# A change to a kernel

A Trainium2 kernel in raw Bass. Each change is traced through the code before it is run; then its result is given, and at the end why.

## The inputs

From the reference program:

~~~python
D_MODEL = 1024
BATCH = 1
SEQ = 512
DEPTH = 1
D_MIX = D_MODEL
N_MIXERS = 4
GROUP_W = D_MIX // N_MIXERS
HEAD_DIM = 64
N_HEADS_G = GROUP_W // HEAD_DIM
SSD_STATE = 128
SSD_CONV = 4
SSD_CHUNK = 128
RWKV_DECAY_LORA = 32
RWKV_A_LORA = 32
RWKV_GATE_LORA = 64
RWKV_GN_EPS = 64e-5
GLA_DK = GROUP_W // 2
GLA_HEAD_K = GLA_DK // N_HEADS_G
GLA_GATE_LORA = 16
GLA_GATE_TAU = 16.0
GLA_CHUNK = 64
MLSTM_CONV = 4
MLSTM_CHUNK = 64
N_EXPERTS = 32
TOP_K = 4
D_EXPERT = D_MODEL
SWIGLU_LIMIT = 7.0
SWIGLU_ALPHA = 1.702
EXPERT_BLOCK = 128
PLE_DIM = 256
DEEPNORM_ALPHA = (2 * DEPTH) ** 0.25
DEEPNORM_BETA = (8 * DEPTH) ** -0.25
LN_EPS = 1e-5
NORM_EPS = 1e-5
SSD_SPLITS = (GROUP_W, GROUP_W, SSD_STATE, SSD_STATE, N_HEADS_G)
RWKV_SPLITS = (GROUP_W, GROUP_W, GROUP_W, RWKV_DECAY_LORA, RWKV_A_LORA, RWKV_GATE_LORA)
GLA_SPLITS = (GLA_DK, GLA_DK, GROUP_W, GLA_GATE_LORA, GROUP_W)
MLSTM_SPLITS = (GROUP_W, GROUP_W, GROUP_W, N_HEADS_G, N_HEADS_G, GROUP_W)
DEPTH_2 = 2
def setup_inputs(seed=0):
    out = dict(first_inputs(seed))
    for name, value in second_inputs(seed + 1).items():
        if name != "x":
            out[name + "_2"] = value
    return out
def setup_inputs(seed=0):
    import zlib
    import numpy as np
    out = dict(_drawn_inputs(seed))
    spreads = {}
    factors = {'mlstm_i_b': 8.0,
     'da_lambda_2': 3.295,
     'da_norm_g_2': 21.443,
     'hg_lb_fwd_2': 8.0,
     'hg_lb_bwd_2': 8.0,
     'hg_norm_g_2': 29.585,
     'conv_b_2': 6.618,
     'mem_2': 3.163,
     'w_mem_kv_2': 3.192}
    for name, (base, spread) in spreads.items():
        noise = np.random.default_rng([zlib.crc32(name.encode()), seed]).standard_normal(out[name].shape)
        drawn = base * np.exp(spread * noise) if base else spread * noise
        out[name] = __import__('jax').numpy.asarray(drawn.astype(out[name].dtype))
    for name, factor in factors.items():
        out[name] = (out[name] * factor).astype(out[name].dtype)
    return out
~~~

## The kernel

This version passes the check below. Parts that the changes do not touch are left out, as marked.

~~~python
from contextlib import ExitStack, contextmanager
import numpy as np
import concourse.bass as bass
from concourse import mybir
F32 = mybir.dt.float32
I32 = mybir.dt.int32
F32R = mybir.dt.float32r
ALU = mybir.AluOpType
ACT = mybir.ActivationFunctionType
AX = mybir.AxisListType
P = 128
S = 512
NT = S // P
D = 1024
DT = D // P
# ... lines 16 to 18 left out
FT = FF // P
# ... lines 20 to 46 left out
def constants():
# ... lines 48 to 59 left out
    quad = (s // 4 == t // 4) & (s <= t)
# ... lines 61 to 136 left out
def stage(nc, *names):
    with ExitStack() as ctx:
        sems = [ctx.enter_context(nc.semaphore(n)) for n in names]
# ... lines 140 to 144 left out
def lasting(nc, *names):
    with ExitStack() as ctx:
        sems = [ctx.enter_context(nc.semaphore(n)) for n in names]
# ... lines 148 to 160 left out
    def all(self):
        self.eng.wait_ge(self.sem, self.n)
# ... lines 163 to 169 stand in the diff
    def ps(self, ctx, name, shape):
        self.made += 1
        return ctx.enter_context(self.nc.psum_tensor(f"{name}_{self.made}", shape, F32))
    def c(self, name, rows=P, part=None, width=P, base=0):
        held, (o, n) = (self.const, CONST[name]) if name in CONST else (self.first, FIRST[name])
        if part is not None:
            o, n = o + part * width, width
        return held[base:rows, o:o + n]
# ... lines 178 to 180 left out
def load(K, pairs):
    nc = K.nc
    with stage(nc, "loaded") as (block, loaded):
        @block.sync
        def _(sp):
            for dst, src in pairs:
                sp.dma_start(dst, src).then_inc(loaded, 16)
            sp.wait_ge(loaded, 16 * len(pairs))
SLOT = [2 * (h % 2) + h // 2 for h in range(H)]
def split(K, x, high, low):
    nc = K.nc
    with stage(nc, "high_ready", "low_ready") as (block, high_ready, low_ready):
        @block.scalar
        def _(act):
            for k in range(x.shape[1]):
                nc.scalar.activation(high[:, k, :], x[:, k, :], ACT.Copy).then_inc(high_ready, 1)
        @block.vector
        def _(dve):
            for k in range(x.shape[1]):
                dve.wait_ge(high_ready, k + 1)
                nc.vector.tensor_tensor(low[:, k, :], x[:, k, :], high[:, k, :], ALU.subtract).then_inc(low_ready, 1)
def project(K, w, n_tiles, kt, high, low, n, out, residual=None, alpha=1.0, ring=4):
# ... lines 203 to 205 left out
    with ExitStack() as ctx:
        raw = K.sb(ctx, "w_raw", [P, ring, kt * P])
        wh = K.sb(ctx, "w_high", [P, ring, kt * P], F32R)
        wl = K.sb(ctx, "w_low", [P, ring, kt * P], F32R)
        acc = K.ps(ctx, "acc", [P, ring, 512])
        with stage(nc, *[f"loaded{r}" for r in range(ring)], "high_ready", "low_ready", "product", "taken") as (block, *sems):
            loaded, (high_ready, low_ready, product, taken) = sems[:ring], sems[ring:]
            @block.sync
            def _(sp):
                for r in range(ring):
                    sp.dma_start(raw[:, r, :], w[r]).then_inc(loaded[r], 16)
                if rounds > 1:
                    with sp.Fori(1, rounds) as i:
                        for r in range(ring):
                            sp.wait_ge(low_ready, (i - 1) * ring + (r + 1))
                            sp.dma_start(raw[:, r, :], w[bass.ds(i * ring + r, 1), :, :].rearrange("a p k -> (a p) k")).then_inc(loaded[r], 16)
            @block.scalar
            def _(act):
                def round_of(i, first):
                    for r in range(ring):
# ... lines 226 to 228 left out
                        nc.scalar.activation(wh[:, r, :], raw[:, r, :], ACT.Copy).then_inc(high_ready, 1)
# ... lines 230 to 234 left out
            def _(dve):
# ... lines 236 to 244 left out
                def round_of(i, first):
                    for r in range(ring):
                        dve.wait_ge(high_ready, i * ring + (r + 1))
                        nc.vector.tensor_tensor(wl[:, r, :], raw[:, r, :], wh[:, r, :], ALU.subtract).then_inc(low_ready, 1)
# ... lines 249 to 258 left out
            def _(pe):
                def round_of(i, first):
                    for r in range(ring):
                        pe.wait_ge(high_ready, i * ring + (r + 1))
# ... lines 263 to 268 left out
                        pe.wait_ge(low_ready, i * ring + (r + 1))
# ... lines 270 to 278 left out
def parts_of(K, x, n=S):
    with ExitStack() as ctx:
        high = K.sb(ctx, "x_high", [P, x.shape[1], n], F32R)
        low = K.sb(ctx, "x_low", [P, x.shape[1], n], F32R)
        split(K, x, high, low)
        yield high, low
NORM_SEMS = ["x_mean", "x_centred", "x_squared", "x_var", "x_root", "x_inverse", "x_spread", "x_scaled", "x_biased",
             "x_high", "x_low"]
EARLY_SEMS = ["e_summed", "e_shift", "e_prepared", "e_centred", "e_squared"]
class Early:
    def __init__(self, K, x, m, mu, var, sq, sems):
        self.K, self.x, self.m, self.mu, self.var, self.sq = K, x, m, mu, var, sq
        self.summed, self.shift, self.prepared, self.centred, self.squared = sems
# ... lines 292 to 300 left out
        self.K.nc.tensor.matmul(self.mu, weight, total, start=True, stop=True).then_inc(self.shift, 1)
    def pe_start(self, pe):
        self.K.nc.tensor.matmul(self.var[:, 0:P], self.K.c("ones"), self.K.c("zeros"), start=True, stop=False)
    def pe_square(self, pe, j):
        pe.wait_ge(self.squared, j + 1)
        quarter_sums(self.K, self.var, self.sq(j))
    def pe_offset(self, pe, j):
        pe.wait_ge(self.centred, j + 1)
# ... lines 309 to 312 left out
    def dve_centre(self, dve, j):
        self.K.nc.vector.tensor_tensor(self.x[:, j, :], self.x[:, j, :], self.mu, ALU.subtract).then_inc(self.centred, 1)
# ... lines 315 to 326 stand in the diff
        mm = K.nc.tensor.matmul(out[32 * c:32 * c + 32, 0:P], weight, sq[:, c * P:(c + 1) * P], start=False, stop=stop)
    return mm
class Norm:
    def __init__(self, K, x, gain, bias, mu, spare, sq, root, sems, high=None, low=None):
        self.K, self.x, self.gain, self.bias, self.mu, self.spare, self.sq = K, x, gain, bias, mu, spare, sq
        self.root, self.high, self.low = root, high, low
        (self.mean_ready, self.centred, self.squared, self.var_ready, self.root_ready, self.inverse, self.spread,
         self.scaled, self.biased, self.high_ready, self.low_ready) = sems
# ... lines 335 to 349 left out
    def pe(self, pe):
        nc, K = self.K.nc, self.K
        nc.tensor.matmul(self.spare[:, 0:P], K.c("ones"), K.c("zeros"), start=True, stop=False)
        for j in range(DT):
            pe.wait_ge(self.squared, j + 1)
# ... lines 355 to 359 left out
    def pe_early(self, pe, last, offset):
        quarter_sums(self.K, self.spare, last)
        pe.wait_ge(self.mean_ready, 1)
        quarter_sums(self.K, self.spare, offset, self.K.c("minus128", P, 0, 1).to_broadcast([P, 32]), True).then_inc(self.var_ready, 1)
        self.pe_spread(pe)
    def pe_spread(self, pe):
        nc, K = self.K.nc, self.K
# ... lines 367 to 371 left out
    def act_squares(self, act):
        nc = self.K.nc
        for j in range(DT):
            act.wait_ge(self.centred, j + 1)
            nc.scalar.activation(self.sq(j), self.x[:, j, :], ACT.Square).then_inc(self.squared, 1)
        self.act_root(act)
    def act_root(self, act):
        nc = self.K.nc
        act.wait_ge(self.var_ready, 1)
        nc.scalar.activation(self.root, self.spare[:, 0:P], ACT.Sqrt, bias=self.K.c("eps", P, 0, 1)).then_inc(self.root_ready, 1)
    def act_results(self, act):
        nc = self.K.nc
        for j in range(DT):
# ... lines 385 to 387 left out
            else:
                nc.scalar.activation(self.high[:, j, :], self.x[:, j, :], ACT.Identity, bias=self.bias(j)).then_inc(self.high_ready, 1)
    def act_bias(self, act, j):
        act.wait_ge(self.low_ready, j + 1)
        self.K.nc.scalar.activation(self.x[:, j, :], self.x[:, j, :], ACT.Identity, bias=self.bias(j)).then_inc(self.biased, 1)
    def dve(self, dve, mean_made):
        nc, K, x = self.K.nc, self.K, self.x
        if not mean_made:
            dve.wait_ge(self.mean_ready, 1)
        for j in range(DT):
            nc.vector.tensor_tensor(x[:, j, :], x[:, j, :], self.mu, ALU.subtract).then_inc(self.centred, 1)
        dve.wait_ge(self.centred, DT)
# ... lines 400 to 402 left out
    def act_early(self, act, offset):
        self.K.nc.scalar.activation(offset, self.mu, ACT.Square).then_inc(self.mean_ready, 1)
        self.act_root(act)
    def dve_early(self, dve):
        nc, x = self.K.nc, self.x
        def centre(j):
            nc.vector.tensor_tensor(x[:, j, :], x[:, j, :], self.mu, ALU.subtract).then_inc(self.centred, 1)
# ... lines 410 to 434 left out
def last_norm(K, x, gain, bias, out):
    nc = K.nc
    with ExitStack() as ctx:
        sq = K.sb(ctx, "sq", [P, DT, S])
# ... lines 439 to 489 left out
        self.nc, self.a, self.mem, self.raw, self.wh, self.wl, self.out = K.nc, a, mem, raw, wh, wl, out
        self.high, self.low, self.count = K.mem_parts[:, 0, :, :], K.mem_parts[:, 1, :, :], 2 * MEM_TILES
    def signals(self, sems):
        self.mem_in, self.split_h, self.split_l = sems[0:3]
        self.loaded, (self.w_high, self.w_low, self.product, self.taken), self.stored = sems[3:5], sems[5:9], sems[9:11]
# ... lines 495 to 546 left out
def recurrences(K, U, gate_up, g, bonus, y, memory):
    nc = K.nc
    L = [slice(c * P, (c + 1) * P) for c in range(NT)]
# ... lines 550 to 555 left out
    with ExitStack() as ctx:
# ... lines 557 to 582 left out
        sq = K.sb(ctx, "sq", [P, 2, S])
# ... lines 584 to 1134 left out
def opening(K, a, x, y, U, lora, gate_up, g, bonus):
    nc = K.nc
    L = [slice(c * P, (c + 1) * P) for c in range(NT)]
# ... lines 1138 to 1142 left out
    with ExitStack() as c1:
        high = K.sb(c1, "x_high", [P, DT, S], F32R)
        low = K.sb(c1, "x_low", [P, DT, S], F32R)
        raw = K.sb(c1, "w_raw", [P, 2, D])
        wh = K.sb(c1, "w_high", [P, 2, D], F32R)
        wl = K.sb(c1, "w_low", [P, 2, D], F32R)
# ... lines 1149 to 1170 left out
        py, pz, pzt = ([G[:, 2 * f + i, :].rearrange("p (h t) -> p h t", t=P) for i in range(2)] for f in range(3))
# ... lines 1172 to 1178 left out
        def dst_of(n):
            src, dst, t = items[n]
# ... lines 1181 to 1188 left out
        with stage(nc, *names) as (block, *sems):
# ... lines 1190 to 1389 left out
            def _(act):
# ... lines 1391 to 1394 left out
                def high_part(n):
                    act.wait_ge(loaded[n % 2], 16 * (n // 2) + 16)
                    if n >= 2:
                        act.wait_ge(product, n - 1)
                    nc.scalar.activation(wh[:, n % 2, :], raw[:, n % 2, :], ACT.Copy).then_inc(high_ready, 1)
# ... lines 1400 to 1662 left out
def arrival(K, a, x, y, gates, kept, gain, bias):
    nc = K.nc
    with ExitStack() as ctx:
        high = K.sb(ctx, "y_high", [P, DT, S], F32R)
        low = K.sb(ctx, "y_low", [P, DT, S], F32R)
        raw = K.sb(ctx, "w_raw", [P, 3, D])
        wh = K.sb(ctx, "w_high", [P, 2, D], F32R)
        wl = K.sb(ctx, "w_low", [P, 2, D], F32R)
        xt = y[:, :, :].rearrange("p j s -> p (j s)").rearrange("p (j d) -> p j d", d=D)
        sq = K.sb(ctx, "sq", [P, DT, S])
# ... lines 1673 to 1693 left out
        spare = K.ps(ctx, "spare", [P, S])
# ... lines 1695 to 1699 left out
        with stage(nc, *names, *NORM_SEMS) as (block, *sems):
# ... lines 1701 to 1791 left out
            def _(act):
                def high_part(n):
                    act.wait_ge(loaded[n % 3], 16 * (n // 3) + 16)
                    if n >= 2:
                        act.wait_ge(product, n - 1)
                    nc.scalar.activation(wh[:, n % 2, :], raw[:, n % 3, :], ACT.Copy).then_inc(w_split_h, 1)
# ... lines 1798 to 1868 left out
CW = 2048
SLOTS = P
AHEAD = 2
RAW = 6
PARTS = 4
TRASH = S
ROWS = S + SLOTS
def mixture(K, a, x, gates, kept, gain, shift):
# ... lines 1877 to 1879 left out
    with ExitStack() as ctx:
# ... lines 1881 to 1883 left out
        spare = K.sb(ctx, "spare", [P, 1])
# ... lines 1885 to 1891 left out
        before = K.sb(ctx, "before", [P, NT - 1, EXPERTS])
# ... lines 1893 to 1895 left out
        with ExitStack() as held:
# ... lines 1897 to 1903 left out
            sg = K.sb(held, "sg", [P, 512])
# ... lines 1905 to 1907 left out
            wh = K.sb(held, "wh", [P, PARTS, CW], F32R)
            wl = K.sb(held, "wl", [P, PARTS, CW], F32R)
            raw = K.sb(held, "raw", [P, RAW, CW])
# ... lines 1911 to 1920 left out
        late = sg[:, 0:P].rearrange("p (j e) -> p j e", j=NT)
        with stage(nc, *[f"loaded{r}" for r in range(RAW)], "mask_ready", "placed", "few_ready", "number_ready", "g_high", "copied", "gates_turned",
# ... lines 1923 to 2096 left out
            def _(act):
                def high_part(e, m, first):
                    act.wait_ge(loaded[m % RAW], e * (CHUNKS // RAW * 16) + (16 * (m // RAW) + 16))
                    if not (first and m < PARTS):
                        act.wait_ge(used, e * CHUNKS + (m - PARTS + 1))
                    nc.scalar.activation(wh[:, m % PARTS, :], raw[:, m % RAW, :], ACT.Copy).then_inc(w_high, 1)
# ... lines 2103 to 2272 left out
        self.nc, self.over, self.over_ready, self.x_in, self.w, self.bias, self.late, self.out, self.pd = K.nc, over, over_ready, x_in, w, bias, late, out, pd
        self.pg, self.pv = pu[:, 0:2, :], pu[:, 2:4, :]
        (self.ones_ready, self.x_loaded, self.loaded, self.up, self.clipped, self.sigmoid, self.value, self.glu, self.down, self.added) = sems
# ... lines 2276 to 2284 left out
            self.sg = K.sb(held, "sg", [P, 2, S])
# ... lines 2286 to 2371 left out
class Embedding:
    def __init__(self, K, ctx, sems, a, x, gain, bias, acc, bank, mu, spare):
        self.K, self.nc, self.a, self.x, self.acc, self.bank = K, K.nc, a, x, acc, bank
# ... lines 2375 to 2391 left out
        self.y_in, self.loaded = sems[:NT], sems[NT:NT + 3]
# ... lines 2393 to 2407 left out
    def tensor(self, pe):
        K, nc, x, norm, acc, bank = self.K, self.nc, self.x, self.norm, self.acc, self.bank
        p_high, p_low, v_high, v_low, wh, wl, high, low = self.p_high, self.p_low, self.v_high, self.v_low, self.wh, self.wl, self.high, self.low
# ... lines 2411 to 2466 left out
    def scalar(self, act):
        nc, acc, norm = self.nc, self.acc, self.norm
        def high_part(n):
            act.wait_ge(self.loaded[n % 3], 16 * (n // 3) + 16)
            if n >= 2:
                act.wait_ge(self.product, n - 1)
            nc.scalar.activation(self.wh[:, n % 2, :], self.raw[:, n % 3, :], ACT.Copy).then_inc(self.w_split_h, 1)
# ... lines 2474 to 2496 left out
    def vector(self, dve):
        nc, x, high, low, g = self.nc, self.x, self.high, self.low, self.g
        def low_part(n):
            dve.wait_ge(self.w_split_h, n + 1)
            nc.vector.tensor_tensor(self.wl[:, n % 2, :], self.raw[:, n % 3, :], self.wh[:, n % 2, :], ALU.subtract).then_inc(self.w_split_l, 1)
        low_part(0)
        low_part(1)
        for k in range(DT):
            dve.wait_ge(self.turned, k + 1)
            nc.vector.tensor_tensor(x[:, k, :], x[:, k, :], self.bank[k % 3], ALU.add).then_inc(self.added, 1)
            if k:
                dve.wait_ge(self.x_split_h, k)
                nc.vector.tensor_tensor(low[:, k - 1, :], x[:, k - 1, :], high[:, k - 1, :], ALU.subtract).then_inc(self.x_split_l, 1)
        dve.wait_ge(self.x_split_h, DT)
        nc.vector.tensor_tensor(low[:, DT - 1, :], x[:, DT - 1, :], high[:, DT - 1, :], ALU.subtract).then_inc(self.x_split_l, 1)
# ... lines 2512 to 2523 left out
def first_block(K, a, x, outer):
    nc = K.nc
    with ExitStack() as ctx:
        gates = K.sb(ctx, "gates", [P, NT, EXPERTS])
        c1 = ctx.enter_context(ExitStack())
# ... lines 2529 to 2554 left out
FIRST_TILES = 3
# ... lines 2556 to 2559 left out
TILE_AT = [16, 17, 18, 19, 12, 13, 14, 15, 24, 25, 26, 27, 20, 21, 22, 23] + list(range(12)) + [32, 33, 34, 28, 29, 30, 31, 35]
NTILE = 36
T_FF, T_Q, T_I, T_FB, T_DQ, T_DK, T_DV, T_MX, T_G = 0, 4, 8, 12, 16, 20, 24, 28, 31
OUT_UNITS = [(t, f) for f in (0, 1) for t in range(4)] + [(t, f) for t in range(4, 8) for f in (0, 1)]
def mixers(K, a, layer, x, cs, sn, gain, bias):
# ... lines 2565 to 2567 left out
    with ExitStack() as ctx:
        with ExitStack() as c0:
            high = K.sb(c0, "x_high", [P, DT, S], F32R)
            low = K.sb(c0, "x_low", [P, DT, S], F32R)
            raw = K.sb(c0, "w_raw", [P, 3, D])
            wh = K.sb(c0, "w_high", [P, FIRST_TILES, D], F32R)
            wl = K.sb(c0, "w_low", [P, 2, D], F32R)
        with ExitStack() as c1:
# ... lines 2576 to 2578 left out
            turned_t = K.sb(c1, "rope_t", [P, S])
            mem_p = K.sb(c1, "mem_p", [P, S])
            quad = {}
            late = {}
            for name in QUADS:
# ... lines 2584 to 2589 stand in the diff
            ends = K.sb(c1, "ends", [P, H, NT])
            lb = K.sb(c1, "lb", [P, 3, 2, H])
            eps = K.sb(c1, "eps", [P, 2])
            neglam = K.sb(c1, "neglam", [P, 2])
# ... lines 2594 to 2599 left out
            L = K.ps(c1, "lev", [P, 4, 512])
# ... lines 2601 to 2605 left out
            dq, dk, dv = quad["dq"], quad["dk"], quad["dv"]
            dvt, hgate, mx, dout = quad["hff"], quad["hfb"], quad["hq"], quad["sums"]
            prob, mem_kv, mout = quad["z0"], quad["vt"], quad["z1"]
            hsq, hsd, dsq = quad["z1"], quad["z2"][:, 0, :], quad["z2"][:, 0:2, :]
# ... lines 2610 to 2615 stand in the diff
            mvt = attt[:, 1024:2048].rearrange("p (t c) -> p t c", t=2)
            kv_k = mem_kv[:, 0:2, :].rearrange("p a (h m) -> p (a h) m", m=MEM)
            kv_v = mem_kv[:, 2:4, :].rearrange("p a (h m) -> p (a h) m", m=MEM)
# ... lines 2619 to 2628 left out
            def y_high_tile(t):
                return yh[:, t, :] if t < DT else dparts[:, 0, t - DT, :]
            def y_low_tile(t):
# ... lines 2632 to 2637 stand in the diff
                return list(range(NT - 1, -1, -1)) if d else list(range(NT))
            def half_of(i):
                return 4 << (i - 1)
# ... lines 2641 to 2656 left out
            with stage(nc, *names) as (block, *sems):
# ... lines 2658 to 2666 left out
                early = Early(K, x, 6, K.mu[:, :], K.spare[:, :], lambda j: kk[j // 4][:, j % 4, :], sems[-len(NORM_SEMS) - len(EARLY_SEMS):-len(NORM_SEMS)])
                norm = Norm(K, x, gain, bias, X0[:, :], X1[:, :], lambda j: xsq[j // 4][:, j % 4, :], turned_t[:, 0:P],
                            norm_sems, high, low)
                x_low = norm.low_ready
                loaded = [loaded0, loaded1, loaded2]
# ... lines 2672 to 2678 stand in the diff
                            t, f = OUT_UNITS[n - NTILE]
                            src = a["w_out_2"][layer][t][:, f * 6 * P:(f + 1) * 6 * P]
                        else:
                            src = a["w_in_2"][layer][TILE_AT[n]]
                        sp.dma_start(raw[:, n % 3, 0:unit_width(n)], src).then_inc(loaded[n % 3], 16)
                        if n == 1 and layer == 0:
                            sp.dma_start(pos[:, :], a["positions_2"].to_broadcast([P, S])).then_inc(positions_in, 16)
# ... lines 2686 to 2693 stand in the diff
                @block.tensor
                def _(pe):
                    def room_for(n):
                        if n >= 31:
                            pe.wait_ge(taken, n)
                        elif n >= 2:
                            pe.wait_ge(taken, n - 1)
                    def tile(n, half=None):
# ... lines 2702 to 2708 stand in the diff
                            nc.tensor.matmul(o, wh[:, n % 3, c], high[:, k, :], start=(k == 0), stop=False)
                            nc.tensor.matmul(o, wh[:, n % 3, c], low[:, k, :], start=False, stop=False)
                        if not half:
                            pe.wait_ge(low_ready, n + 1)
# ... lines 2713 to 2717 left out
                    def first_tiles():
                        for k in range(DT):
# ... lines 2720 to 2731 stand in the diff
                                c = slice(k * P, (k + 1) * P)
                                mm = nc.tensor.matmul(bank_of(n), wl[:, n % 2, c], high[:, k, :], start=False, stop=(k == DT - 1))
# ... lines 2734 to 2804 left out
                    def rot(i):
                        pe.wait_ge(taken, T_DQ + i + 1)
                        pe.wait_ge(rot_used, i) if i else pe.wait_ge(lam_exp, 1)
                        src = dq if i < 4 else dk
                        nc.tensor.matmul(X1[:, :], K.c("rot"), src[:, i % 4, :], start=True, stop=True).then_inc(rot_done, 1)
# ... lines 2810 to 2860 left out
                    def sums(n):
# ... lines 2862 to 2879 left out
                    def d_means(heads):
                        pe.wait_ge(d_squared, heads[-1] + 1)
                        if heads[0] == 0:
                            pe.wait_ge(taken, NTILE)
# ... lines 2884 to 2894 left out
                        token_spread(d_bank(h), dsd[:, h, :]).then_inc(d_spread, 1)
                    def out_unit(i, between=None):
# ... lines 2897 to 2903 stand in the diff
                            if t >= 4:
                                pe.wait_ge(w_taken, t - 3)
                            elif t in (0, 2):
# ... lines 2907 to 2917 left out
                        pe.wait_ge(low_ready, n + 1)
# ... lines 2919 to 2922 left out
                    def mem_scores(n):
                        h, j = steps[n]
                        if j == 0:
                            pe.wait_ge(taken, (30, 30, 31, NTILE)[h])
# ... lines 2927 to 3033 left out
                    for i in range(4, len(OUT_UNITS)):
                        if i == len(OUT_UNITS) - 3:
                            early.pe_shift(pe, dv[:, 0, :])
                        out_unit(i, squares if i == len(OUT_UNITS) - 1 else None)
                    early.pe_offset(pe, 7)
# ... lines 3039 to 3049 stand in the diff
                        nc.scalar.activation(destination[n], bank_of(n), func).then_inc(taken, 1)
                    def after(n):
                        take(n)
                        high_part(n + 3)
# ... lines 3054 to 3107 left out
                    def d_square(h):
# ... lines 3109 to 3111 left out
                        nc.scalar.activation(dsq[:, h % 2, :], dout[:, h, :], ACT.Square).then_inc(d_squared, 1)
                    def d_sqrt(i):
                        act.wait_ge(d_mean, i + 1)
                        src = (acc[:, 0, 0:2 * P], acc[:, 0, 0:P], X1[:, 0:P])[i]
                        dst = dsd[:, (0, 2, 3)[i]:(2, 3, 4)[i], :]
                        nc.scalar.activation(dst, src.rearrange("p (h t) -> p h t", t=P), ACT.Sqrt, scale=1.0 / share ** 2, bias=eps[:, 1:2]).then_inc(d_root, 1)
# ... lines 3118 to 3135 left out
                    def y_high(src, t):
                        nc.scalar.activation(y_high_tile(t), src, ACT.Copy).then_inc(yh_ready, 1)
                    if layer:
# ... lines 3139 to 3145 stand in the diff
                    nc.scalar.activation(lb[:, 0, :, :], lb[:, 0, :, :], ACT.Sigmoid).then_inc(lb_ready, 1)
                    for n in range(0, 4):
# ... lines 3148 to 3208 left out
                    nc.scalar.activation(hsq[:, :, :], hout[:, :, :], ACT.Square).then_inc(h_squared, 1)
# ... lines 3210 to 3214 left out
                    nc.scalar.activation(hsd, L[:, 0, :], ACT.Sqrt, bias=eps[:, 0:1]).then_inc(h_root, 1)
# ... lines 3216 to 3267 left out
                    high_part(NTILE + 4)
                    act.wait_ge(d_normed, H)
# ... lines 3270 to 3285 stand in the diff
                        step(nc.vector.tensor_scalar(angle, angle, K.c("freq", P, 0, 1), None, ALU.mult))
                    def rope_turns():
# ... lines 3288 to 3356 left out
                    def keep(d, i):
# ... lines 3358 to 3363 left out
                        for j in (0, 1):
                            dve.wait_ge(matched, 14 * d + 4 + 2 * (i - 1) + j + 1)
                            dst = query_side(att[:, 2 * j:2 * j + 2, :].rearrange("p c (h t) -> p (c h) t", t=P), i, d)
                            src = L[:, 2 * (i % 2) + j, :].rearrange("p (g n m) -> p g n m", g=2 * H, m=half_of(i))
                            nc.vector.copy_predicated(dst, m, src).then_inc(kept, 1)
# ... lines 3369 to 3613 left out
                    for i in range(5, len(OUT_UNITS)):
# ... lines 3615 to 3621 left out
                        elif OUT_UNITS[i - 1][1]:
                            out_take(OUT_UNITS[i - 1][0])
                            early.add(dve, dv[:, 0, :], OUT_UNITS[i - 1][0], w_taken)
                    for t in range(2, 6):
                        early.dve_centre(dve, t)
                    for t in (6, 7):
# ... lines 3628 to 3633 stand in the diff
    wcol, bcol = COLS["conv_w_2"][0] + 3 * 2 * FT * layer, COLS["conv_b_2"][0] + 2 * FT * layer
    PART = FT // 2
    UP = 2 * FT
    UNITS = UP + 2 * DT
    with ExitStack() as ctx:
        with ExitStack() as c0:
            sq = K.sb(c0, "sq", [P, DT, S])
        high = K.sb(ctx, "x_high", [P, DT, S], F32R)
        low = K.sb(ctx, "x_low", [P, DT, S], F32R)
        hh = K.sb(ctx, "h_high", [P, FT, S], F32R)
        hl = K.sb(ctx, "h_low", [P, FT, S], F32R)
# ... lines 3645 to 3652 stand in the diff
        with stage(nc, "loaded0", "loaded1", "loaded2", "high_ready", "low_ready", "product", "centre", "sides", "silu", "full", "done",
                   "done_low", "taken", *EARLY_SEMS, *NORM_SEMS) as (block, *sems):
            loaded = sems[:3]
# ... lines 3656 to 3672 stand in the diff
                        src = w_down[t][:, f * PART * P:(f + 1) * PART * P]
                    sp.dma_start(raw[:, u % 3, 0:width(u)], src).then_inc(loaded[u % 3], 16)
            @block.tensor
            def _(pe):
                def up_low(u):
                    o = ps[:, u // 2 % 2, u % 2, :]
                    pe.wait_ge(low_ready, u + 1)
                    for k in range(DT):
                        c = slice(k * P, (k + 1) * P)
                        mm = nc.tensor.matmul(o, wl[:, u % 2, c], high[:, k, :], start=False, stop=(k == DT - 1))
                    mm.then_inc(product, 1)
                def first_up():
                    for k in range(DT):
# ... lines 3686 to 3693 stand in the diff
                            nc.tensor.matmul(ps[:, u // 2 % 2, u % 2, :], wh(u)[:, c], low[:, k, :], start=False, stop=False)
                    for u in range(FIRST_TILES):
                        up_low(u)
                def up(n, g):
# ... lines 3698 to 3704 stand in the diff
                        nc.tensor.matmul(o, wh(u)[:, c], low[:, k, :], start=False, stop=False)
                    up_low(u)
                def down(t, f, between=None):
                    u, o = UP + 2 * t + f, acc[:, t % 2, :]
                    if t >= 2 and f == 0:
# ... lines 3710 to 3716 stand in the diff
                        nc.tensor.matmul(o, wh(u)[:, c], hl[:, f * PART + k, :], start=False, stop=False)
                    if between is not None:
                        between()
                    pe.wait_ge(low_ready, u + 1)
# ... lines 3721 to 3736 left out
                    down(t, 1, squares if t == DT - 1 else None)
                early.pe_offset(pe, DT - 1)
# ... lines 3739 to 3758 stand in the diff
                        high_part(2 * n + 3)
                    middle(n, 0)
                    high_part(2 * n + 4 if n < FT - 1 else UP + 1)
# ... lines 3762 to 3765 left out
                    nc.scalar.activation(sg[:, :], cv[:, 0, :], ACT.Silu).then_inc(silu, 1)
                    act.wait_ge(full, n + 1)
# ... lines 3768 to 3781 stand in the diff
                    nc.vector.scalar_tensor_tensor(cv[:, g, 1:S], ps[:, n % 2, g, 0:S - 1], K.cols[:, o:o + 1], cv[:, g, 1:S],
                                                   ALU.mult, ALU.add).then_inc(sides, 1)
# ... lines 3784 to 3788 left out
                def take(t):
                    dve.wait_ge(product, UP + 2 * t + 2)
# ... lines 3791 to 3795 left out
                for n in range(FT):
# ... lines 3797 to 3804 left out
                    nc.vector.tensor_tensor(sg[:, :], cv[:, 1, :], sg[:, :], ALU.mult).then_inc(full, 1)
                    dve.wait_ge(full, n + 1)
                    dve.wait_ge(done, n + 1)
                    nc.vector.tensor_tensor(hl[:, n, :], sg[:, :], hh[:, n, :], ALU.subtract).then_inc(done_low, 1)
                    dve.wait_ge(done_low, n + 1)
                for t in range(DT):
                    if t:
# ... lines 3812 to 3814 left out
                        early.add(dve, total[:, :], t - 1, taken)
                early.dve_prepare(dve, DT - 1, ALPHA2)
                for t in range(DT - 1):
                    early.dve_centre(dve, t)
# ... lines 3819 to 3824 stand in the diff
        sn = K.sb(ctx, "sn", [P, S])
        K.spare = K.ps(ctx, "x_var", [P, S])
        for layer in range(2):
# ... lines 3828 to 3853 left out
        "w_in_2": np.stack([tiles_of(w) for w in i["w_in_2"]]),
# ... lines 3855 to 3874 left out
        K = Kit(nc, const, cols)
        K.mem_parts = mem_parts
# ... lines 3877 to 3889 left out
~~~

## The check

Each version is built for the chip and then run in the instruction-level simulator with its race detector on. The run must end, and the outputs must be finite and agree with the reference within bounds. A version can fail by a data race, a semaphore race, a deadlock, NaN or inf, wrong values, a read of memory that it has not written, or a refusal by the build. The simulator fills memory that was never written with NaN and refuses most reads of bytes that still belong to an earlier tile.

## Change 1, to the kernel above

~~~diff
--- before.py
+++ after.py
@@ -163,7 +163,7 @@
 class Kit:
     def __init__(self, nc, const, cols):
         self.nc, self.const, self.cols, self.first, self.mu, self.made = nc, const, cols, None, None, 0
-        self.spare, self.last_square = None, None
+        self.spare, self.last_square, self.ahead = None, None, None
     def sb(self, ctx, name, shape, dtype=F32):
         self.made += 1
         return ctx.enter_context(self.nc.sbuf_tensor(f"{name}_{self.made}", shape, dtype))
@@ -315,12 +315,11 @@
     def dve_take(self, dve, j, made):
         dve.wait_ge(self.prepared, j - self.m + 1)
         self.K.nc.vector.tensor_tensor(self.x[:, j, :], self.x[:, j, :], made, ALU.add).then_inc(self.centred, 1)
-    def act_squares(self, act):
-        nc = self.K.nc
-        nc.scalar.activation(self.sq(DT - 1)[:, 0:1], self.K.c("eps", P, 0, 1), ACT.Sqrt)
-        for j in range(DT):
-            act.wait_ge(self.centred, j + 1)
-            nc.scalar.activation(self.sq(j), self.x[:, j, :], ACT.Square).then_inc(self.squared, 1)
+    def act_warm(self, act):
+        self.K.nc.scalar.activation(self.sq(DT - 1)[:, 0:1], self.K.c("eps", P, 0, 1), ACT.Sqrt)
+    def act_square(self, act, j):
+        act.wait_ge(self.centred, j + 1)
+        self.K.nc.scalar.activation(self.sq(j), self.x[:, j, :], ACT.Square).then_inc(self.squared, 1)
 def quarter_sums(K, out, sq, weight=None, stop=False):
     weight = K.c("mean1024", P, 0, 32) if weight is None else weight
     for c in range(NT):
@@ -2584,6 +2583,10 @@
                 with ExitStack() as c2:
                     if name == "dq":
                         late["da_parts"] = K.sb(c2, "da_parts", [P, 2, H, S], F32R)
+                    if name == "sums":
+                        late["ahead_0"] = K.sb(c2, "ahead", [P, 2, D], F32R)
+                    if name == "z0":
+                        late["ahead_1"] = K.sb(c2, "ahead", [P, 2, D], F32R)
                     if name == "dv":
                         late["positions"] = K.sb(c2, "positions", [P, S], I32)
                 quad[name] = K.sb(c1, name, [P, H, S])
@@ -2610,6 +2613,11 @@
             dsd = quad["z2"][:, 2, :].rearrange("p (h t) -> p h t", t=P)
             xsq = [quad["z0"], quad["z1"]]
             dparts = late["da_parts"]
+            ahead, given = K.ahead, 0 if K.ahead is None else FIRST_TILES
+            queries = quad["hq"][:, :, :].rearrange("p h s -> p (h s)")
+            totals = quad["sums"][:, :, :].rearrange("p h s -> p (h s)")
+            next_raw = [queries[:, 0:D], queries[:, D:2 * D], totals[:, 0:D]]
+            next_high = [late["ahead_0"][:, 1, :], late["ahead_1"][:, 0, :], late["ahead_1"][:, 1, :]]
             pos, angle, turns = late["positions"], dk[:, 0, :], dk[:, 1, :]
             attt = att[:, :, :].rearrange("p h s -> p (h s)")
             pT = attt[:, 0:1024].rearrange("p (a t q) -> p a t q", a=2, q=P)
@@ -2632,6 +2640,10 @@
                 return yl[:, t, :] if t < DT else dparts[:, 1, t - DT, :]
             def unit_width(n):
                 return D if n < NTILE else 6 * P
+            def raw_of(n):
+                return ahead[n][0] if n < given else raw[:, n % 3, 0:unit_width(n)]
+            def high_of(n):
+                return ahead[n][1] if n < given else wh[:, n % 3, 0:unit_width(n)]
             def bank_of(n):
                 return L[:, 3, :] if n == 2 else acc[:, n % 2 if n < 30 else 0, :]
             def order(d):
@@ -2672,7 +2684,11 @@
                 steps = [(h, j) for h in range(H) for j in range(NT)]
                 @block.sync
                 def _(sp):
-                    for n in range(NTILE + len(OUT_UNITS)):
+                    if given:
+                        sp.dma_start(raw[:, 0, :], a["w_in_2"][layer][TILE_AT[3]]).then_inc(loaded[0], 16)
+                        sp.dma_start(raw[:, 1, :], a["w_in_2"][layer][TILE_AT[4]]).then_inc(loaded[1], 16)
+                        sp.dma_start(raw[:, 2, :], a["w_in_2"][layer][TILE_AT[5]]).then_inc(loaded[2], 16)
+                    for n in range(2 * given, NTILE + len(OUT_UNITS)):
                         if n >= 3:
                             sp.wait_ge(low_ready, n - 2)
                         if n >= NTILE:
@@ -2686,8 +2702,13 @@
                         if n == T_MX + 3:
                             sp.wait_ge(chunk_done, 8)
                             sp.dma_start(mem_kv[:, :, :].rearrange("p h (a m) -> p (h a) m", m=MEM), a["mem_kv"][layer]).then_inc(mem_in, 16)
+                    for u in range(FIRST_TILES):
+                        n = NTILE + len(OUT_UNITS) + u
+                        sp.dma_start(next_raw[u], a["w_up_2"][layer][u // 2][:, u % 2 * D:(u % 2 + 1) * D]).then_inc(loaded[n % 3], 16)
                 @block.gpsimd
                 def _(pool):
+                    if given:
+                        pool.wait_ge(low_ready, given)
                     nc.gpsimd.memset(att[:, :, :], 0.0).then_inc(cleared, 1)
                     pool.wait_ge(chunk_done, 4)
                     nc.gpsimd.memset(att[:, :, :], 0.0).then_inc(cleared, 1)
@@ -2702,7 +2723,7 @@
                         o = bank_of(n)
                         ks = range(DT) if half is None else range(4 * half, 4 * half + 4)
                         if not half:
-                            pe.wait_ge(high_ready, n + 1)
+                            pe.wait_ge(high_ready, n + 1 - given)
                             room_for(n)
                         for k in ks:
                             c = slice(k * P, (k + 1) * P)
@@ -2720,12 +2741,12 @@
                             c = slice(k * P, (k + 1) * P)
                             pe.wait_ge(norm.high_ready, k + 1)
                             for n in range(FIRST_TILES):
-                                if k == 0:
+                                if k == 0 and n >= given:
                                     pe.wait_ge(high_ready, n + 1)
-                                nc.tensor.matmul(bank_of(n), wh[:, n, c], high[:, k, :], start=(k == 0), stop=False)
+                                nc.tensor.matmul(bank_of(n), high_of(n)[:, c], high[:, k, :], start=(k == 0), stop=False)
                             pe.wait_ge(x_low, k + 1)
                             for n in range(FIRST_TILES):
-                                nc.tensor.matmul(bank_of(n), wh[:, n, c], low[:, k, :], start=False, stop=False)
+                                nc.tensor.matmul(bank_of(n), high_of(n)[:, c], low[:, k, :], start=False, stop=False)
                         for n in range(FIRST_TILES):
                             pe.wait_ge(low_ready, n + 1)
                             for k in range(DT):
@@ -2897,7 +2918,7 @@
                         n = NTILE + i
                         t, f = OUT_UNITS[i]
                         o = L[:, t % 4, :]
-                        pe.wait_ge(high_ready, n + 1)
+                        pe.wait_ge(high_ready, n + 1 - given)
                         if f == 0:
                             pe.wait_ge(yh_ready, 6)
                             pe.wait_ge(yl_ready, 6)
@@ -3039,11 +3060,14 @@
                 @block.scalar
                 def _(act):
                     def high_part(n):
-                        act.wait_ge(loaded[n % 3], 16 * (n // 3) + 16)
+                        act.wait_ge(loaded[n % 3], 16 * ((n - given) // 3) + 16)
                         if n >= 3:
                             act.wait_ge(product, n - 2)
-                        r = slice(0, unit_width(n))
-                        nc.scalar.activation(wh[:, n % 3, r], raw[:, n % 3, r], ACT.Copy).then_inc(high_ready, 1)
+                        nc.scalar.activation(high_of(n), raw_of(n), ACT.Copy).then_inc(high_ready, 1)
+                    def next_part(u):
+                        n = NTILE + len(OUT_UNITS) + u
+                        act.wait_ge(loaded[n % 3], 16 * ((n - given) // 3) + 16)
+                        nc.scalar.activation(next_high[u], next_raw[u], ACT.Copy)
                     def take(n):
                         act.wait_ge(product, n + 1)
                         func = ACT.Sigmoid if n < T_Q else ACT.Copy
@@ -3139,7 +3163,7 @@
                         norm.act_early(act, xsq[0][:, 0, :])
                     else:
                         norm.act_squares(act)
-                    for n in range(FIRST_TILES):
+                    for n in range(given, FIRST_TILES):
                         high_part(n)
                     norm.act_results(act)
                     act.wait_ge(lb_diff, 2)
@@ -3270,16 +3294,22 @@
                     y_high(dout[:, 3, :], 11)
                     for i in range(5, len(OUT_UNITS)):
                         high_part(NTILE + i)
-                    early.act_squares(act)
+                    early.act_warm(act)
+                    for j in (0, 1):
+                        early.act_square(act, j)
+                    for u in range(FIRST_TILES):
+                        next_part(u)
+                    for j in range(2, DT):
+                        early.act_square(act, j)
                 @block.vector
                 def _(dve):
                     step = Own(dve, own)
                     def low_part(n):
-                        dve.wait_ge(high_ready, n + 1)
+                        if n >= given:
+                            dve.wait_ge(high_ready, n + 1 - given)
                         if n >= 2:
                             dve.wait_ge(product, n - 1)
-                        r = slice(0, unit_width(n))
-                        nc.vector.tensor_tensor(wl[:, n % 2, r], raw[:, n % 3, r], wh[:, n % 3, r], ALU.subtract).then_inc(low_ready, 1)
+                        nc.vector.tensor_tensor(wl[:, n % 2, 0:unit_width(n)], raw_of(n), high_of(n), ALU.subtract).then_inc(low_ready, 1)
                     def rope_angle():
                         dve.wait_ge(positions_in, 16)
                         step(nc.vector.tensor_copy(angle, pos[:, :]))
@@ -3628,6 +3658,7 @@
                         dve.wait_ge(product, NTILE + OUT_UNITS.index((t, 1)) + 1)
                         early.dve_take(dve, t, L[:, t % 4, :])
             K.last_square = kk[1][:, 3, :]
+            K.ahead = list(zip(next_raw, next_high))
 def feed_forward(K, a, layer, x, gain, bias):
     nc = K.nc
     w_up, w_down = a["w_up_2"][layer], a["w_down_2"][layer]
@@ -3645,8 +3676,10 @@
         raw = K.sb(ctx, "w_raw", [P, 3, PART * P])
         whs = K.sb(ctx, "w_high", [P, 2 * D + PART * P], F32R)
         wl = K.sb(ctx, "w_low", [P, 2, PART * P], F32R)
+        with ExitStack() as c1:
+            next_cv = K.sb(c1, "ahead", [P, 2, D], F32R)
         cv = K.sb(ctx, "cv", [P, 2, S])
-        sg = K.sb(ctx, "sg", [P, S])
+        sg = K.sb(ctx, "sg", [P, 2 * S])[:, 0:S]
         total = K.sb(ctx, "x_sum", [P, S])
         ps = K.ps(ctx, "ps", [P, 2, 2, S])
         acc = K.ps(ctx, "acc", [P, 2, S])
@@ -3656,17 +3689,26 @@
             high_ready, low_ready, product, centre, sides, silu, full, done, done_low, taken = sems[3:13]
             norm = Norm(K, x, gain, bias, K.mu[:, :], K.spare[:, :], None, cv[:, 0, 0:P], sems[13 + len(EARLY_SEMS):], high, low)
             early = Early(K, x, 7, K.mu[:, :], K.spare[:, :], lambda j: sq[:, j, :], sems[13:13 + len(EARLY_SEMS)])
+            ahead = K.ahead
+            next_high = [next_cv[:, 0, :], next_cv[:, 1, :], whs[:, PART * P:PART * P + D]]
+            following = FIRST_TILES if layer == 0 else 0
             def width(u):
-                return DT * P if u < UP else PART * P
+                return DT * P if u < UP or u >= UNITS else PART * P
+            def raw_of(u):
+                return ahead[u][0] if u < FIRST_TILES else raw[:, u % 3, 0:width(u)]
             def wh(u):
+                if u < FIRST_TILES:
+                    return ahead[u][1]
                 at = u % 3 * D if u < UP else (2 * D, 0)[u % 2]
                 return whs[:, at:at + width(u)]
             @block.sync
             def _(sp):
-                for u in range(UNITS):
-                    if u >= 3:
+                for u in range(FIRST_TILES, UNITS + following):
+                    if u >= 6:
                         sp.wait_ge(low_ready, u - 2)
-                    if u < UP:
+                    if u >= UNITS:
+                        src = a["w_in_2"][layer + 1][TILE_AT[u - UNITS]]
+                    elif u < UP:
                         src = w_up[u // 2][:, u % 2 * DT * P:(u % 2 + 1) * DT * P]
                     else:
                         t, f = (u - UP) // 2, u % 2
@@ -3686,8 +3728,6 @@
                         c = slice(k * P, (k + 1) * P)
                         pe.wait_ge(norm.high_ready, k + 1)
                         for u in range(FIRST_TILES):
-                            if k == 0:
-                                pe.wait_ge(high_ready, u + 1)
                             nc.tensor.matmul(ps[:, u // 2 % 2, u % 2, :], wh(u)[:, c], high[:, k, :], start=(k == 0), stop=False)
                         pe.wait_ge(norm.low_ready, k + 1)
                         for u in range(FIRST_TILES):
@@ -3698,7 +3738,7 @@
                     u, o = 2 * n + g, ps[:, n % 2, g, :]
                     if n >= 2 and g == 0:
                         pe.wait_ge(sides, 4 * (n - 1))
-                    pe.wait_ge(high_ready, u + 1)
+                    pe.wait_ge(high_ready, u + 1 - FIRST_TILES)
                     for k in range(DT):
                         c = slice(k * P, (k + 1) * P)
                         nc.tensor.matmul(o, wh(u)[:, c], high[:, k, :], start=(k == 0), stop=False)
@@ -3710,7 +3750,7 @@
                         pe.wait_ge(taken, t - 1)
                     if t == 0:
                         pe.wait_ge(done_low, (f + 1) * PART)
-                    pe.wait_ge(high_ready, u + 1)
+                    pe.wait_ge(high_ready, u + 1 - FIRST_TILES)
                     for k in range(PART):
                         c = slice(k * P, (k + 1) * P)
                         nc.tensor.matmul(o, wh(u)[:, c], hh[:, f * PART + k, :], start=(f == 0 and k == 0), stop=False)
@@ -3739,20 +3779,24 @@
             @block.scalar
             def _(act):
                 def high_part(u):
-                    act.wait_ge(loaded[u % 3], 16 * (u // 3) + 16)
+                    act.wait_ge(loaded[u % 3], 16 * (u // 3))
                     if u > UP:
                         act.wait_ge(product, u - 1)
-                    elif u >= 3:
+                    else:
                         act.wait_ge(product, u - 2)
-                    nc.scalar.activation(wh(u), raw[:, u % 3, 0:width(u)], ACT.Copy).then_inc(high_ready, 1)
+                    nc.scalar.activation(wh(u), raw_of(u), ACT.Copy).then_inc(high_ready, 1)
+                def next_part(i):
+                    u = UNITS + i
+                    act.wait_ge(loaded[u % 3], 16 * (u // 3))
+                    if i == 2:
+                        act.wait_ge(product, UNITS - 1)
+                    nc.scalar.activation(next_high[i], raw[:, u % 3, 0:D], ACT.Copy)
                 def middle(n, g):
                     act.wait_ge(product, 2 * n + g + 1)
                     o = n + FT * g
                     nc.scalar.activation(cv[:, g, :], ps[:, n % 2, g, :], ACT.Identity, bias=K.cols[:, bcol + o:bcol + o + 1],
                                          scale=K.cols[:, wcol + 2 * FT + o:wcol + 2 * FT + o + 1]).then_inc(centre, 1)
                 norm.act_early(act, sg[:, :])
-                for u in range(FIRST_TILES):
-                    high_part(u)
                 norm.act_results(act)
                 for n in range(FT):
                     if n < FT - 1:
@@ -3768,14 +3812,22 @@
                     nc.scalar.activation(hh[:, n, :], sg[:, :], ACT.Copy).then_inc(done, 1)
                 for u in range(UP + 2, UNITS):
                     high_part(u)
-                early.act_squares(act)
+                early.act_warm(act)
+                for i in range(following - 1):
+                    next_part(i)
+                for j in range(DT - 1):
+                    early.act_square(act, j)
+                if following:
+                    next_part(2)
+                early.act_square(act, DT - 1)
             @block.vector
             def _(dve):
                 def low_part(u):
-                    dve.wait_ge(high_ready, u + 1)
+                    if u >= FIRST_TILES:
+                        dve.wait_ge(high_ready, u + 1 - FIRST_TILES)
                     if u >= 2:
                         dve.wait_ge(product, u - 1)
-                    nc.vector.tensor_tensor(wl[:, u % 2, 0:width(u)], raw[:, u % 3, 0:width(u)], wh(u), ALU.subtract).then_inc(low_ready, 1)
+                    nc.vector.tensor_tensor(wl[:, u % 2, 0:width(u)], raw_of(u), wh(u), ALU.subtract).then_inc(low_ready, 1)
                 def left(n, g):
                     dve.wait_ge(centre, 2 * n + g + 1)
                     o = wcol + n + FT * g
@@ -3819,6 +3871,7 @@
                 dve.wait_ge(product, UNITS)
                 early.dve_take(dve, DT - 1, acc[:, (DT - 1) % 2, :])
         K.last_square = sq[:, DT - 1, :]
+        K.ahead = [(raw[:, i, 0:D], next_high[i]) for i in range(FIRST_TILES)]
 def second_block(K, a, x, out):
     with ExitStack() as ctx:
         cs = K.sb(ctx, "cs", [P, S])
~~~

### Trace

1. The hunks, in order.
- `Kit.ahead` is added, initially `None`.
- `act_squares` of `Early` becomes `act_warm` and `act_square(j)`.
- `mixers` gains overlays `ahead_0` (under `sums`) and `ahead_1` (under `z0`), [P,2,D] F32R.
- `next_raw` lies in `hq` and in the first half of `sums`. `next_high` lies in the second half of `sums` and in `z0`.
- `raw_of` and `high_of` choose the carried tiles for n < `given`.
- The SP loop starts at `2 * given`, with three direct loads when `given`, and gains three tail loads on `loaded[n % 3]`.
- The Pool memset waits for `low_ready` when `given`.
- The PE, ACT and DVE thresholds on `high_ready` and `loaded` shift by `given`. `next_part` is added on ACT.
- `feed_forward` takes units 0 to 2 from `K.ahead`, loads from unit 3, and for layer 0 loads three tiles of the next layer. It adds `next_cv` and widens `sg`.

2. Counts in `mixers`, layer 0. `K.ahead` is `None`, so `given` is 0. SP runs n = 0 to 51, because NTILE is 36 and `OUT_UNITS` has 8 + 8 = 16 entries. `high_part(0)` waits for 16 on `loaded[0]`; `high_part(25)` waits on `loaded[1]` for 16·8+16 = 144, which is the ninth load of that slot (1, 4, ..., 25). The counts are those of the old code, and the `n == 1` positions load still happens.

3. Counts in layer 1. `given` is 3. The direct loads put tiles 3, 4 and 5 in slots 0, 1 and 2. `high_part(3)` waits for 16·(0//3)+16 = 16, the first increment group. SP at n = 6 waits for `low_ready` 4, so tile 3 has been read before slot 0 is overwritten. `high_ready` for tile 3 is awaited at 1 and tile 3 is the first rounding, so this agrees. `positions_in` is not loaded at n = 1, but that line already required `layer == 0`.

4. Tail loads in `mixers`, layer 0. For u = 0, 1, 2, n is 52, 53, 54, and the semaphores are `loaded[1]`, `loaded[2]` and `loaded[0]`. `next_part(0)` waits for 16·(52//3)+16 = 16·17+16 = 288. Slot 1 receives tiles 1, 4, ..., 49, which are 17 loads, and 52 is the eighteenth, so 288 is the right total. The final totals are sound.

5. Does anything separate the tail load from the previous load on the same semaphore? The body is `n = NTILE + len(OUT_UNITS) + u` followed at once by `sp.dma_start(next_raw[u], ...).then_inc(loaded[n % 3], 16)`. No `wait_ge` stands in it. The last wait on SP is for n = 51, `sp.wait_ge(low_ready, n - 2)`, that is 49. That count says `low_part(48)` has finished, so the load of tile 48 has landed. It says nothing of tiles 49, 50 and 51.

6. By hand for slot 1. Tile 49 is issued after `low_ready` reaches 47. Tiles 50 and 51 follow after 48 and 49. Then 52 is issued into `next_raw[0]` on `loaded[1]`. Tile 49's transfer can still be in flight with `loaded[1]` somewhere from 256 to 272. `high_part(49)` waits for 16·(49//3)+16 = 272. Increments of load 52 can fill that count before all of tile 49 has landed. The Trainium skill's DMA page states just this: two DMAs in flight sharing a semaphore let the lower threshold pass early, because each engine posts its own increment. Issuing both on SP gives no completion order.

7. Could an earlier consumer of tile 49 order it? `high_part(49)` on ACT is the very wait in question, and SP does not wait for it, for `high_ready` 50 or for `low_ready` 50. In the loop proper the next use of the slot would have been n = 52 with `low_ready` 50, which covers tile 49; the tail lacks that. The same holds for 50 against 53 on `loaded[2]` and for 51 against 54 on `loaded[0]`. The question ends in a fault: one wait that different increments can meet, on all three semaphores.

8. Destination bytes of the tail loads. `next_raw` covers `hq` (alias `mx`) and `sums` heads 0 and 1 (alias `dout`). `low_part(48)` waits for `product` 47, which is output unit 10; units with f = 1 have completed by then. Those contract the later half of y, which includes the tiles made from `dout`. The remaining readers are in lines left out, so no overwrite is shown.

9. ACT's `next_part` writes. `next_high` overwrites `sums` heads 2 and 3 and `z0`. It follows `high_part(51)`, which waited for `product` 50, so the y tiles were used. ACT's own `y_high(dout[:, 3, :], 11)` comes earlier on ACT with the output products between. `kk`, used by `early`, is assigned in left-out lines; `z0` as a square buffer belongs to `xsq` of the opening norm.

10. `feed_forward`. SP starts at u = 3; u = 3, 4, 5 fill fresh slots and u = 6 waits for `low_ready` 4. `high_part(3)` waits for 16·(3//3) = 16, which matches. The loads at UNITS and beyond keep `sp.wait_ge(low_ready, u - 2)`, so unit UNITS−3 of that slot is consumed before its semaphore is reused. These tail loads are ordered, in contrast with step 5.

11. `next_part(2)` there writes `whs[:, PART*P:PART*P+D]` after `product` UNITS−1. Old tail units occupy offset 0 or 2D by `(2 * D, 0)[u % 2]`; the last unit UNITS−1 is odd and lies at offset 0 to PART·P, just below the new slice. The even unit at 2D has its low and high products done at UNITS−1. This closes. Whether the carried addresses avoid the next stage's new buffers depends on allocation lines left out.

12. Weighing. The deciding defect is in `mixers`, layer 0, and is met first in the run: three unguarded loads reuse `loaded[0..2]` while waits for the preceding loads may be open. It is present from the absence of an ordering, whichever transfer lands first. The different destinations avoid a plain overlapping write, but the wait can be met by the wrong increments. The expected report is a semaphore race.

Verdict before the run: it fails with a semaphore race (chance of passing: 8 in 100).

### Result

The version failed with a semaphore race.

~~~text
SemaphoreRace: SP (I-8250) increments semaphore 101:loaded1 from 272 to 288 and is not ordered after Activation (I-11267)'s wait for it >= 272, which can be met by SP (I-8245) (incremented it to 272) and also by this update: on hardware the wait may pass after either.
~~~

## Trying a fix

Step 5 found it: update I-8250, 272 to 288 on `loaded1`, is the tail load n = 52; I-8245 is tile 49's. Each tail load needs the loop's `low_ready` wait, n - 2, which proves the slot's previous tile awaited and landed.

~~~diff
--- before.py
+++ after.py
@@ -2705,4 +2705,5 @@
                     for u in range(FIRST_TILES):
                         n = NTILE + len(OUT_UNITS) + u
+                        sp.wait_ge(low_ready, n - 2)
                         sp.dma_start(next_raw[u], a["w_up_2"][layer][u // 2][:, u % 2 * D:(u % 2 + 1) * D]).then_inc(loaded[n % 3], 16)
                 @block.gpsimd
~~~

The waits are for 50, 51 and 52, so `low_part(49)`, `low_part(50)` and `low_part(51)` have ended, each behind the ACT wait on its slot. The total of `low_ready` is 52, and the last low part needs `product` 50 and `high_part(51)`, neither of which waits for a tail load, so no cycle appears. Both layers are covered. The remaining risk is the carried buffers: their addresses against later tiles rest on left-out allocations, and a byte race may have been hidden. Chance of passing: 80 in 100.

The patched version passed the check.

The run confirms that the three waits remove the report and that no other fault shows in this check; the patched version was not run on a chip. The patch cures the fault. It gives up only the early issue of the tail loads, which now start after `low_part(49)`, `low_part(50)` and `low_part(51)`; the carried tiles remain. The loads of `feed_forward` at `UNITS` and beyond already have this wait, and no other printed place needs mending. The forecast's doubt about carried buffers rested on left-out allocations.

## Why change 1 failed

The rule, for equal increments such as these of 16, is that an increment which a `>=` wait did not count must be ordered after that wait, or after the increments that the wait counted. Before the change the last load was n = 51 and each load from n = 3 on stood behind `sp.wait_ge(low_ready, n - 2)`, so no load followed without it.

A chip could be harmed: the Trainium skill's DMA page says two in-flight DMAs on one semaphore can satisfy the lower count early and leave stale data, here in `raw`.

The trace in hindsight. The verdict before the run was right. Steps 5 and 6 decided it, and they hold.

Two details are wrong, and the finding uses neither. Step 9 says `high_part(51)` "waited for `product` 50"; the line is `act.wait_ge(product, n - 2)`, so the value is 49, which leaves output units 13 to 15 open and does not show that the y tiles were used up. Step 8 says "units with f = 1 have completed by then"; `product` 47 covers output units 0 to 10, while (5, 1), (6, 1) and (7, 1) are units 11, 13 and 15.

Steps 8, 9 and 11 left readers and addresses open because the lines are left out. The patched version keeps those overlays and passes the same check, so no fault was reported there.

To carry over. When loads are added after a ring loop and reuse its semaphores, check that each one is ordered after the wait for the previous load on that semaphore, or after that load's own increments, even if its destination is a different buffer. Waiting for the consumer of the previous load, as the patch does, is one way to have that order.
